# A change to a kernel

A Trainium2 kernel in raw Bass. Each change is traced through the code before it is run; then its result is given, and at the end why.

## The inputs

From the reference program:

~~~python
D_MODEL = 1024
BATCH = 1
SEQ = 512
DEPTH = 2
GRID_W = 64
CTX_LEN = 256
N_MIXERS = 2
N_MLA = (DEPTH + 1) // 2
N_HYENA = DEPTH // 2
MLA_HEADS = 16
QK_NOPE = 64
QK_ROPE = 32
QK_DIM = QK_NOPE + QK_ROPE
V_HEAD = 64
Q_LORA = 512
KV_LORA = 256
ROPE_THETA = 10000.0
Q_BLOCK = 128
HY_BANDS = 16
HY_POS_DIM = 1 + 2 * HY_BANDS
HY_FILTER_HIDDEN = 64
HY_DECAY_SLOW = math.log(100.0) / 1.5
HY_DECAY_FAST = math.log(100.0) / 0.3
HY_FILTER_INIT = 0.02
D_FF = 2816
EPS = 1e-6
F32 = jnp.float32
DEPTH_2 = 1
SSM_WIDTH = D_MODEL // 2
SSM_GROUP_SIZE = 16
SSM_GROUPS = SSM_WIDTH // SSM_GROUP_SIZE
SSM_STATE = 64
DT_MIN = 1e-3
DT_MAX = 1e-1
POOL_WIDTH = D_MODEL // 2
POOL_WINDOWS = (2, 4, 8, 16)
POOL_GROUPS = len(POOL_WINDOWS)
POOL_GROUP = POOL_WIDTH // POOL_GROUPS
N_IN = 2 * SSM_WIDTH + 2 * POOL_WIDTH + 2 * D_MODEL
_drawn_inputs = setup_inputs
def setup_inputs(seed=0):
    out = dict(first_inputs(seed))
    for name, value in second_inputs(seed + 1).items():
        if name != "x":
            out[name + "_2"] = value
    return out
def setup_inputs(seed=0):
    import zlib
    import numpy as np
    out = dict(_drawn_inputs(seed))
    spreads = {}
    factors = {'mla_g_q': 8.0,
     'hy_b_out': 8.0,
     'ffn_conv_b': 2.734,
     'b_in_2': 7.982,
     'ssm_log_dt_2': 45.384,
     'ssm_lam_re_2': 64.0,
     'ssm_lam_im_2': 38.432,
     'ssm_b_re_2': 54.736,
     'ssm_b_im_2': 58.968,
     'ssm_c_re_2': 56.36,
     'ssm_c_im_2': 55.88,
     'ssm_b_glu_2': 54.767}
    for name, (base, spread) in spreads.items():
        noise = np.random.default_rng([zlib.crc32(name.encode()), seed]).standard_normal(out[name].shape)
        drawn = base * np.exp(spread * noise) if base else spread * noise
        out[name] = jnp.asarray(drawn.astype(out[name].dtype))
    for name, factor in factors.items():
        out[name] = (out[name] * factor).astype(out[name].dtype)
    return out
~~~

## The kernel

This version passes the check below. Parts that the changes do not touch are left out, as marked.

~~~python
import math
from contextlib import ExitStack, contextmanager
import numpy as np
import concourse.bass as bass
from concourse import mybir
F32 = mybir.dt.float32
F32R = mybir.dt.float32r
ALU = mybir.AluOpType
ACT = mybir.ActivationFunctionType
AX = mybir.AxisListType
ds = bass.ds
P = 128
D = 1024
L = 512
LC = 256
LK = L + LC
KD = D // P
HEADS = 16
NOPE, ROPE, VH = 64, 32, 64
QL, KVL = 512, 256
DFF = 2816
KF = DFF // P
NUP = 2 * KF
# ... lines 24 to 26 left out
GRID_W = 64
# ... lines 28 to 41 left out
FIRST_TILE, CHUNKS = {}, {}
_t = 0
for _name, _count, _chunks in STAGES:
    FIRST_TILE[_name], CHUNKS[_name] = _t, _chunks
# ... lines 46 to 63 left out
def repeat(eng, count, *per):
    marks = [(t, k, t.n) for t, k in per]
    with eng.Fori(0, count) as i:
        for t, k, _ in marks:
            t.step = i * k
        yield i
    for t, k, n in marks:
        assert t.n - n == k, (t.n - n, k)
        t.step = 0
        t.n = n + k * count
def build(nc, a):
    with ExitStack() as ctx:
# ... lines 76 to 85 left out
        def sem(name):
            return ctx.enter_context(nc.semaphore(name))
        X = place("X", [P, KD, L], F32)
        HH = place("HH", [P, KD, L], F32R)
        HL = place("HL", [P, KD, L], F32R)
# ... lines 91 to 95 left out
        MODC = place("MODC", [P, 16], F32)
        SC = place("SC", [P, 128], F32)
        NMX = SC[:, 64:72]
        MACC = SC[:, 72:88]
        SUMS = SC[:, 88:96]
        RSUM = SC[:, 16:24]
        AB = place("AB", [P, 4, KD], F32)
        ONES = place("ONES", [P, P], F32)
        IDENT = place("IDENT", [P, P], F32)
# ... lines 105 to 109 left out
            def put(self, name, shape, dt=F32):
                t = place(name, shape, dt, at=self.at)
                self.at = (self.at + 4 * int(np.prod(shape[1:])) + 31) // 32 * 32
                return t
        r = Region()
        V = r.put("V", [P, 6, HEADS * VH])
        p_at = r.at
        PR = [r.put(f"PR{i}", [P, 4, LK]) for i in range(2)]
        pt_at = r.at
        PT = r.put("PT", [P, 6, L])
        KP = [r.put(f"KP{i}", [P, LK]) for i in range(2)]
        Q = [r.put(f"Q{i}", [P, L]) for i in range(2)]
        QTAB = r.put("QTAB", [P, L])
        CKH = r.put("CKH", [P, 2, LK], F32R)
        CKL = r.put("CKL", [P, 2, LK], F32R)
        CQH = r.put("CQH", [P, 4, L], F32R)
        CQL = r.put("CQL", [P, 4, L], F32R)
        MF = [Region(r.at - 4 * 8 * L + 4 * D * i).put(f"MF{i}", [P, D]) for i in range(4)]
# ... lines 128 to 135 stand in the diff
        HCH = r.put("HCH", [P, KD, LC], F32R)
        HCL = r.put("HCL", [P, KD, LC], F32R)
        KCOS = r.put("KCOS", [P // 2, L])
        KSIN = r.put("KSIN", [P, L])
        cc_at = r.at
        CCB = r.put("CCB", [P, D])
        CK32 = Region(cc_at).put("CK32", [P, 2, LK])
# ... lines 143 to 147 left out
        SSQA = r.put("SSQA", [P, LK])
        RTA = r.put("RTA", [P, LK])
# ... lines 150 to 230 left out
        PS = ctx.enter_context(nc.psum_tensor("PS", [P, 8, 512], F32))
        def bank(n, w=512):
            return PS[:, n, 0:w]
        def par(name, k=0, n=1):
            return PAR[:, COL[name] + k:COL[name] + k + n]
        def par_at(name, k):
            return PAR[:, ds(k + COL[name], 1)]
        tile_loaded = [sem(f"tile_loaded{i}") for i in range(2)]
        tile_hi = sem("tile_hi")
        tile_split = sem("tile_split")
# ... lines 241 to 248 stand in the diff
        S = {n: sem("s_" + n) for n in names}
        BY_POOL = (0, 2, 4, 6, 8, 10, 12, 13)
        FROM_ONE = "pt s_tr pv hid bmm cmm yev prd ml".split()
        NORMS = ["x0", "ctx", "cq", "ckx", "ckc", "ffn0", "hy", "ffn1", "fin", "n2", "fin2"]
        NTILES = dict(x0=8, ctx=8, cq=4, ckx=2, ckc=2, ffn0=8, hy=8, ffn1=8, fin=0, n2=8, fin2=0)
        NINDEX = {n: k for k, n in enumerate(NORMS)}
# ... lines 255 to 258 left out
        GAIN = dict(x0=lambda k: (AB[:, 0, k:k + 1], AB[:, 1, k:k + 1]),
# ... lines 260 to 275 left out
        def wide(b, w):
            return PS[:, b:b + 2, :].rearrange("p a n -> p (a n)")[:, 0:w]
        def sp_hyena(sp, ring):
            sp.dma_start(FW3[:, :], a["fw3"]).then_inc(S["hin"], 16)
            sp.dma_start(ADEC[:, :], a["decay"].partition_broadcast(P)).then_inc(S["hin"], 16)
# ... lines 281 to 285 left out
            sp.wait_ge(tile_done, FIRST_TILE["hyin"] + 24)
            sp.dma_start(G[:, :, :], a["idft"]).then_inc(S["g_in"], 16)
# ... lines 288 to 305 left out
        def pe_hyena(pe, linear, first_two, stat, mm3, chunk):
            def taps(c, n):
                pe.wait_ge(S["h2c"], n + 1)
                if not (isinstance(n, int) and n == 0):
                    pe.wait_ge(S["tap_read"], n)
# ... lines 311 to 314 left out
                m.then_inc(S["tapmm"], 1)
            def turn_values(c, tt):
                n = 4 * c + tt
                if n >= 2:
                    pe.wait_ge(S["utl"], n - 1)
# ... lines 320 to 322 left out
                m.then_inc(S["tv"], 1)
            def spectra(c, f):
# ... lines 325 to 328 left out
                if n >= 2:
                    pe.wait_ge(S["zd"], n - 1)
                for part, (xh, xl) in ((2, (PH, PL)), (3, (QH, QLO)), (0, (UTH, UTL)), (1, (UTH, UTL))):
# ... lines 332 to 334 left out
                    if part == 3:
                        m.then_inc(S["dft_h"], 1)
                m.then_inc(tile_done, 1)
            def back(c, ct):
                n = 4 * c + ct
                if n >= 2:
                    pe.wait_ge(S["iev"], n - 1)
# ... lines 342 to 344 left out
                m.then_inc(S["inv"], 1)
            stat("hy", SSQ)
            first_two("hyin", "hy")
            for j in range(2, 6):
                linear("hyin", j, HH, HL, (S["hev"], 0))
                if j == 2:
                    pe.wait_ge(S["hin"], 32)
# ... lines 352 to 357 left out
            pe.wait_ge(S["vp"], 8)
            for tt in range(4):
                turn_values(0, tt)
            pe.wait_ge(S["utl"], 4)
            pe.wait_ge(S["pql"], 4)
            for f in range(4):
                spectra(0, f)
            pe.wait_ge(S["zd"], 3)
            for k in range(4):
                taps(1, 4 + k)
                turn_values(1, k)
                if k == 0:
                    pe.wait_ge(S["zd"], 4)
# ... lines 371 to 388 left out
        def act_hyena(act, norm, squares, load_table):
            def window(n, c, tt, i=0):
                act.wait_ge(S["tap_read"], n)
                act.activation(WN[:, :], ADEC[:, 512 * c:512 * c + 512], ACT.Exp,
                               scale=par_at("tcol", tt)).then_inc(S["window"], 1)
# ... lines 394 to 396 left out
            def taken(j, i=0):
                jj, kind = j // 3, j % 3
# ... lines 399 to 401 left out
                act.activation(PB[j % 2][:, :], bank((OBASE["hyin"] + j) % 2), ACT.Identity,
                               bias=par_at("hbin", i * 2 + ((8, 16, 0)[kind] + jj)), scale=1.0
# ... lines 404 to 453 left out
        def dve_hyena(dve, norm, link, own, columns, sums_ready, add_squares):
# ... lines 455 to 462 left out
                dve.tensor_tensor(TG[:, :], bank(5), WN[:, :], ALU.mult).then_inc(S["tap_read"], 1)
# ... lines 464 to 467 left out
                dve.tensor_tensor(TF[:, :], TF[:, :], TG[:, :], ALU.subtract).then_inc(S["pq"], 1)
# ... lines 469 to 476 left out
            def short_conv(j, i=0):
                jj, kind = j // 3, j % 3
# ... lines 479 to 506 left out
                dve.tensor_tensor(Z[:, 4 + f, :], DT[2][:, :], DT[3][:, :], ALU.add).then_inc(S["zd"], 1)
# ... lines 508 to 511 left out
                dve.tensor_tensor(X1[:, n, :], VP[:, n, :], X1[:, n, :], ALU.mult).then_inc(S["iev"], 1)
# ... lines 513 to 518 left out
                dve.tensor_tensor(xt, xt, TN[j % 2][:, :], ALU.add).then_inc(S["resid"], 1)
# ... lines 520 to 711 left out
        def act_second(act, norm, squares, load_table):
# ... lines 713 to 741 left out
            for j in range(8):
# ... lines 743 to 753 left out
                act.activation(dst, bank((OBASE["in2a"] + j) % 2), ACT.Identity,
                               bias=par("bin2", 8 + j if j < 4 else j - 4), scale=1.0).then_inc(S["p2ev"], 1)
# ... lines 756 to 768 left out
            def scan_turn(i, last):
                def gate(j):
                    act.wait_ge(tile_done, i * 6 + (FIRST_TILE["in2b"] + j + 1))
                    src = bank((OBASE["in2b"] + j) % 2)
                    if j < 2:
                        act.activation(ZAB[:, ds(i + 4 * j, 1), :].rearrange("p a n -> p (a n)"), src, ACT.Silu,
                                       bias=par_at("bin2", i + (4 + 8 * j)), scale=1.0).then_inc(S["p2ev"], 1)
                    else:
                        k = 8 * (j // 4) + j % 2
                        act.activation(GAB[:, ds(i * 2 + k, 1), :].rearrange("p a n -> p (a n)"), src, ACT.Tanh,
                                       bias=SC[:, ds(i * 2 + (104 + k), 1)], scale=0.5).then_inc(S["p2ev"], 1)
# ... lines 780 to 812 left out
            for j in range(4):
# ... lines 814 to 816 left out
                act.activation(TS[j % 2][:, :], bank((OBASE["glu"] + j) % 2), ACT.Tanh, bias=HBG[:, j:j + 1],
                               scale=0.5).then_inc(S["sg"], 1)
# ... lines 819 to 834 left out
        def dve_second(dve, norm, link, own, reduce_angle, add_squares, sums_ready):
# ... lines 836 to 849 left out
            dve.tensor_copy(SC[:, 10:11], ONES[:, 0:1]).then_inc(S["radd"], 1)
# ... lines 851 to 985 left out
            for k in range(2):
                dve.tensor_copy(SC[:, 8 + k:9 + k], ONES[:, 0:1]).then_inc(S["burd"], 1)
# ... lines 988 to 993 left out
            def lo(out, src, hi, sem):
                dve.tensor_tensor(out, src, hi.bitcast(F32), ALU.subtract).then_inc(sem, 1)
            def gated_pool(g):
                dve.wait_ge(*((S["pmm"], g + 1) if g < 3 else (tile_done, FIRST_TILE["poolw"] + 1)))
# ... lines 998 to 1023 left out
            with repeat(dve, 4, (own, 2)) as i:
                for j in range(2):
# ... lines 1026 to 1029 left out
                    dve.wait_ge(tile_done, n + (FIRST_TILE["branch"] + 1))
# ... lines 1031 to 1037 left out
            with dve.Fori(0, 4) as i:
                for j in range(2):
                    n = i * 2 + j
                    dve.wait_ge(tile_done, n + (FIRST_TILE["out2"] + 1))
                    dve.scalar_tensor_tensor(tile_of(X, n), bank((OBASE["out2"] + j) % 2), 0.5, tile_of(X, n),
                                             ALU.mult, ALU.add).then_inc(S["resid"], 1)
                    add_squares(40 + j, j, i, 2)
            dve.wait_ge(S["radd"], 48)
# ... lines 1046 to 1053 left out
        def _(sp):
            def ring(stage, w, j, i=0, per=0):
                t = FIRST_TILE[stage] + j
                n = CHUNKS[stage] * P
                if t >= 2:
                    sp.wait_ge(tile_split, i * per + (t - 1))
                sp.dma_start(RAW[t % 2][:, 0:n],
                             w[ds(i * per + j, 1), :, :].rearrange("a p n -> p (a n)")
                             ).then_inc(tile_loaded[t % 2], 16)
# ... lines 1063 to 1069 left out
            for j in range(16):
# ... lines 1071 to 1075 left out
                if j == 3:
                    sp.dma_start(X[:, :, :], a["x"]).then_inc(S["x_in"], 16)
# ... lines 1078 to 1080 left out
            ring("dq", a["wdq"], 0)
            ring("dq", a["wdq"], 1)
            ring("dq", a["wdq"], 2)
            ring("dq", a["wdq"], 3)
            for j in range(3):
                ring("kv", a["wdkv"], j)
# ... lines 1087 to 1103 stand in the diff
            for l in range(2):
                with sp.Fori(0, KF) as i:
                    for j in range(2):
                        ring(f"up{l}", a[f"wup{l}"], j, i, 2)
                with sp.Fori(0, 4) as i:
                    for j in range(4):
                        ring(f"down{l}", a[f"wdn{l}"], j, i, 4)
                if l == 0:
                    sp_hyena(sp, ring)
            sp_second(sp, ring)
            for k in range(KD):
                sp.wait_ge(S["oready"], k + 1)
                sp.dma_start(a["out"][:, k:k + 1, :], X[:, k:k + 1, :]).then_inc(S["out_done"], 16)
            sp.wait_ge(S["out_done"], 16 * KD)
        @block.gpsimd
        def _(pool):
            pool.memset(ONES[:, :], 1.0).then_inc(S["pchain"], 1)
            pool.memset(SC[:, 0:1], EPS).then_inc(S["pchain"], 1)
            pool.memset(IDENT[:, :], 0.0).then_inc(S["pchain"], 1)
            for k, name in enumerate(FROM_ONE):
                pool.memset(SC[:, 32 + k:33 + k], 0.0).then_inc(S[name], 1)
            pool.wait_ge(S["pchain"], 3)
            pool.affine_select(out=IDENT[:, :], in_=IDENT[:, :], compare_op=ALU.not_equal, fill=1.0,
                               base=0, pattern=[[-1, P]], channel_multiplier=1).then_inc(S["consts"], 1)
            def split(stage, j, i=0, per=0):
                t = FIRST_TILE[stage] + j
                n = CHUNKS[stage] * P
                s = t % 2
# ... lines 1132 to 1138 stand in the diff
                pool.tensor_tensor(WL[s][:, 0:n], RAW[s][:, 0:n], WH[s][:, 0:n].bitcast(F32),
                                   ALU.subtract).then_inc(tile_split, 1)
            pool.wait_ge(S["silu_c"], 2)
            for n, j in enumerate(BY_POOL):
                pool.wait_ge(S[f"first_in{j % 4}"], 16 * (j // 4 + 1))
                if n >= 3:
                    pool.wait_ge(S["ctx_sum"], n - 2)
                pool.tensor_tensor(MX[n % 3][:, :], MF[j % 4][:, :], CCB[:, :], ALU.mult).then_inc(S["ctx_mul"], 1)
# ... lines 1147 to 1158 stand in the diff
                        split(f"up{l}", j, i, 2)
                with pool.Fori(0, 8) as i:
                    for j in range(2):
                        split(f"down{l}", j, i, 2)
                if l == 0:
                    pool_hyena(pool, split)
            pool_second(pool, split)
        @block.tensor
        def _(pe):
            def stat(name, ssq, w=L):
# ... lines 1169 to 1171 left out
                    pe.wait_ge(S["sqrt"], n)
                pe.matmul(bank(7, w), ONES[:, :], ssq[:, 0:w], start=True, stop=True
                          ).then_inc(S["stat"], 1)
            def mm3(out, wh, wl, xh, xl, first, last):
                pe.matmul(out, wh, xh, start=first, stop=False)
                pe.matmul(out, wh, xl, start=False, stop=False)
# ... lines 1178 to 1184 stand in the diff
                for h in range(tiles):
                    t = FIRST_TILE[stage] + j * tiles + h
                    pe.wait_ge(tile_split, i * (per * tiles) + (t + 1))
                    for k in range(kn):
# ... lines 1189 to 1194 stand in the diff
            def first_two(stage, norm):
                t = FIRST_TILE[stage]
                pe.wait_ge(tile_split, t + 2)
                for step in range(KD + KD // 2):
                    for j, k in ((0, step), (1, step - KD // 2)):
# ... lines 1200 to 1203 left out
                        m = mm3(bank((OBASE[stage] + j) % 2), *chunk((t + j) % 2, k), HH[:, k, :], HL[:, k, :],
                                k == 0, k == KD - 1)
                        if k == KD - 1:
                            m.then_inc(tile_done, 1)
            pe.wait_ge(S["filt_in"], 64)
            pe.matmul(PS[0:HID_F, 2, :], FW1[:, :], ZT[:, :], start=True, stop=True).then_inc(S["fmm"], 1)
# ... lines 1210 to 1215 left out
            pe.matmul(PS[0:HID_F, 3, :], FW2[:, :], FA[:, :], start=True, stop=True).then_inc(S["fmm"], 1)
# ... lines 1217 to 1225 left out
            for j in range(3):
# ... lines 1227 to 1229 left out
                pe.wait_ge(*((S["ckv_ev"], 2 * j - 1) if j else (S["cq_sq"], 3)))
                for k in range(KD):
                    m = mm3(bank(b % 2), *chunk(t % 2, k), HH[:, k, :], HL[:, k, :], k == 0, k == KD - 1)
                m.then_inc(S["kv_x"], 1)
                b += 1
                pe.wait_ge(*((S["ckv_ev"], 2 * j) if j else (S["cq_sq"], 4)))
# ... lines 1236 to 1239 left out
                m.then_inc(tile_done, 1)
# ... lines 1241 to 1245 left out
            for j in range(2):
                t = FIRST_TILE["uv"] + j
                pe.wait_ge(tile_split, t + 1)
                for m6 in range(6):
# ... lines 1250 to 1253 left out
                    pe.wait_ge(*((S["krot"], 2 + 4 * n) if n < 2 else (S["v_ev"], n - 1)))
                    for k in range(2):
                        wh = WH[t % 2][:, 512 * k:512 * k + 512]
                        wl = WL[t % 2][:, 512 * k:512 * k + 512]
                        kh = CKH[:, k, m6 * P:(m6 + 1) * P]
                        kl = CKL[:, k, m6 * P:(m6 + 1) * P]
                        pe.matmul(bank(b % 2), kh, wh, start=k == 0, stop=False)
                        pe.matmul(bank(b % 2), kh, wl, start=False, stop=False)
                        m = pe.matmul(bank(b % 2), kl, wh, start=False, stop=k == 1)
                    if m6 < 5:
# ... lines 1264 to 1340 stand in the diff
            for l in range(2):
                if l == 1:
                    pe_hyena(pe, linear, first_two, stat, mm3, chunk)
                stat(f"ffn{l}", SSQ)
                first_two(f"up{l}", f"ffn{l}")
                with pe.Fori(0, KF - 1) as i:
                    for j in range(2):
                        linear(f"up{l}", 2 + j, HH, HL, (S["zc"], NUP * l), i, 2)
                for j in range(2):
                    pe.wait_ge(S["zc"], NUP * (l + 1) - 1 + j)
                    linear(f"down{l}", j, HIDH, HIDL, (S["resid"], RBASE[f"down{l}"]), kn=11, tiles=2,
                           hidden=KF * l if j == 0 else None)
                with pe.Fori(0, 3) as i:
                    for j in range(2):
                        linear(f"down{l}", 2 + j, HIDH, HIDL, (S["resid"], RBASE[f"down{l}"]), i, 2, kn=11, tiles=2)
            pe_second(pe, linear, first_two, stat, mm3, chunk)
        @block.scalar
        def _(act):
# ... lines 1359 to 1362 left out
            act.dma_start(QTAB[:, :], a["qtab"]).then_inc(S["tab_in"], 16)
# ... lines 1364 to 1371 left out
            def norm(name, dst, w, dn, rt, tn, tm, shift=0):
                if name != "x0":
                    root(name, w, dn, rt)
                for k in range(NTILES[name]):
                    g = NBASE[name] + k
                    _, bias = GAIN[name](k)
# ... lines 1378 to 1380 left out
                    if bias is None:
                        act.copy(out, src).then_inc(S["nh"], 1)
                    else:
                        act.activation(out, src, ACT.Identity, bias=bias, scale=1.0).then_inc(S["nh"], 1)
# ... lines 1385 to 1398 left out
            def context_sums(lo, hi):
                for n in range(lo, hi):
                    act.wait_ge(S["ctx_mul"], n + 1)
                    act.activation(MX[n % 3][:, :], MX[n % 3][:, :], ACT.Identity,
                                   accum_out=MODC[:, BY_POOL[n]:BY_POOL[n] + 1]).then_inc(S["ctx_sum"], 1)
# ... lines 1404 to 1412 left out
            for j in range(4):
                if j == 2:
                    norm("ctx", HCH, LC, D, RTA, TA, TB)
                act.wait_ge(tile_done, FIRST_TILE["dq"] + j + 1)
                act.copy(C32[:, j, :], bank((OBASE["dq"] + j) % 2)).then_inc(S["cq_ev"], 1)
                if j >= 2:
                    act.wait_ge(S["cq_add"], j - 1)
                act.activation(MX[j % 2][:, 0:L], bank((OBASE["dq"] + j) % 2), ACT.Square
                               ).then_inc(S["cq_sq"], 1)
            for j in range(2):
                b = OBASE["kv"] + 2 * j
                act.wait_ge(S["kv_x"], j + 1)
                act.copy(CK32[:, j, 0:L], bank(b % 2)).then_inc(S["ckv_ev"], 1)
                act.wait_ge(tile_done, FIRST_TILE["kv"] + j + 1)
                act.copy(CK32[:, j, L:LK], bank((b + 1) % 2, LC)).then_inc(S["ckv_ev"], 1)
                if j == 0:
                    norm("cq", CQH, L, QL, RTA, TA, TB)
# ... lines 1430 to 1433 left out
            norm("ckx", CKH, L, KVL, RTA, TA, TB)
            norm("ckc", CKH, LC, KVL, RTA, TA, TB, shift=L)
            act.wait_ge(S["nl"], NBASE["ckc"] + 2)
            for n in range(12):
                if n % 6 < 5:
                    act.wait_ge(S["proj"], 5 * (n // 6) + n % 6 + 1)
                else:
                    act.wait_ge(tile_done, FIRST_TILE["uv"] + n // 6 + 1)
# ... lines 1442 to 1493 stand in the diff
                if n >= 2:
                    act.wait_ge(S["radd"], i * per + (n - 1))
                act.activation(SQ[j % 2][:, :], X[:, ds(i * per + j, 1), :].rearrange("p a n -> p (a n)"),
                               ACT.Square).then_inc(S["rsq"], 1)
            def ffn_up(l, i):
                n = KF * l
                t = FIRST_TILE[f"up{l}"]
                for half, buf in ((0, ZA), (1, ZG)):
                    act.wait_ge(tile_done, i * 2 + (t + half + 1))
# ... lines 1503 to 1505 left out
                    act.activation(buf[:, :], bank((OBASE[f"up{l}"] + half) % 2), ACT.Identity,
                                   scale=par_at("fcw", i + (l * 3 * NUP + NUP + KF * half)),
                                   bias=par_at("fcb", i + c)).then_inc(S["za"], 1)
# ... lines 1509 to 1533 left out
        def _(dve):
            own = Tally(S["dchain"])
            def link(ins):
                v = own.up()
                ins.then_inc(S["dchain"], 1)
                dve.wait_ge(S["dchain"], v)
# ... lines 1540 to 1542 left out
            def norm(name, src, dst_h, dst_l, w, rt, tn, tm, shift=0):
                if name != "x0":
                    inverse(name, w, rt)
                def low(k):
                    g = NBASE[name] + k
                    _, bias = GAIN[name](k)
                    t = (tn + tm)[k % 4][:, 0:w]
                    hi = dst_h[:, k, shift:shift + w].bitcast(F32)
# ... lines 1551 to 1604 left out
            dve.tensor_copy(SC[:, 2:3], ONES[:, 0:1]).then_inc(S["ab"], 1)
# ... lines 1606 to 1608 left out
            for j in range(4):
                dve.wait_ge(S["cq_sq"], j + 1)
                if j == 0:
                    ins = dve.tensor_copy(SSQA[:, 0:L], MX[0][:, 0:L])
                else:
                    dve.wait_ge(S["cq_add"], j)
                    ins = dve.tensor_tensor(SSQA[:, 0:L], SSQA[:, 0:L], MX[j % 2][:, 0:L], ALU.add)
                ins.then_inc(S["cq_add"] if j < 3 else S["ssq"], 1)
            norm("cq", C32, CQH, CQL, L, RTA, TA, TB)
            filter_layer(1)
            dve.wait_ge(S["ckv_ev"], 4)
# ... lines 1620 to 1622 left out
            dve.tensor_copy(SC[:, 3:4], ONES[:, 0:1]).then_inc(S["ssq"], 1)
            hi = slice(P // 2, P)
            dve.wait_ge(S["tab_in"], 48)
            dve.wait_ge(S["fsin"], 3)
            dve.wait_ge(S["kv_x"], 3)
            b = OBASE["kv"] + 4
            dve.tensor_tensor(K1[hi, :], PS[0:P // 2, b % 2, :], KCOS[:, :], ALU.mult).then_inc(S["krot"], 1)
            dve.tensor_tensor(C32[hi, 0, :], PS[hi, b % 2, :], KSIN[hi, :], ALU.mult).then_inc(S["krot"], 1)
            dve.wait_ge(S["krot"], 2)
            for hb in range(2):
                dve.tensor_tensor(KP[hb][hi, 0:L], K1[hi, :], C32[hi, 0, :], ALU.add).then_inc(S["krot"], 1)
            dve.wait_ge(tile_done, FIRST_TILE["kv"] + 3)
            for hb in range(2):
                dve.tensor_copy(KP[hb][hi, L:LK], PS[0:P // 2, (b + 1) % 2, 0:LC]).then_inc(S["krot"], 1)
            norm("ckx", CK32, CKH, CKL, L, RTA, TA, TB)
            dve.tensor_copy(SC[:, 4:5], ONES[:, 0:1]).then_inc(S["ssq"], 1)
            norm("ckc", CK32, CKH, CKL, LC, RTA, TA, TB, shift=L)
            def mod_rows(j, i=0, per=0, column=0):
                dve.wait_ge(S[f"mod_in{j % 2}"], i * (8 * per) + 16 * (j // 2 + 1))
                dve.tensor_tensor_reduce(MR[j % 2][:, :], MR[j % 2][:, :], CB[:, :], 1.0, 0.0,
                                         ALU.mult, ALU.add, MACC[:, column:column + 1]
                                         ).then_inc(S["mod_used"], 1)
# ... lines 1645 to 1672 stand in the diff
                dve.wait_ge(S["ohi"], i * per + (h + 1))
# ... lines 1674 to 1710 stand in the diff
            dve.wait_ge(S["modx"], 8)
            link(dve.tensor_tensor(MOD[:, 16:96], MOD[:, 16:96], par("modb", 16, 80), ALU.add))
            def residual(stage, j, layer, i=0, per=0, tiles=1, gate=2):
                n = RBASE[stage] + j
                t = FIRST_TILE[stage] + j * tiles + tiles - 1
                xt = X[:, ds(i * per + j, 1), :].rearrange("p a n -> p (a n)")
                dve.wait_ge(tile_done, i * (per * tiles) + (t + 1))
                dve.scalar_tensor_tensor(xt, bank((OBASE[stage] + j) % 2),
                                         MOD[:, ds(i * per + (48 * layer + KD * gate + j), 1)], xt,
                                         ALU.mult, ALU.add).then_inc(S["resid"], 1)
                add_squares(n, j, i, per)
            def add_squares(n, j, i, per):
                dve.wait_ge(S["rsq"], i * per + (n + 1))
                if n or per:
                    dve.wait_ge(S["radd"], i * per + n)
                dve.tensor_tensor(SSQ[:, :], SSQ[:, :], SQ[j % 2][:, :], ALU.add).then_inc(S["radd"], 1)
# ... lines 1727 to 1750 left out
            def sums_ready():
                dve.tensor_copy(SC[:, 3:4], ONES[:, 0:1]).then_inc(S["ssq"], 1)
# ... lines 1753 to 1759 left out
            dve.wait_ge(S["radd"], 8)
            sums_ready()
            for l in range(2):
# ... lines 1763 to 1771 left out
                dve.wait_ge(S["radd"], RBASE[f"down{l}"] + 8)
# ... lines 1773 to 1776 left out
def constants():
# ... lines 1778 to 1784 left out
    inv = (10000.0 ** (-np.arange(0, half, 2, dtype=np.float64) / half)).astype(f4)
    row = np.repeat(np.arange(L // GRID_W, dtype=f4), GRID_W)
# ... lines 1787 to 1796 left out
    turn = (tt[:, None] * (2 * ff[None, :] + 1)) % (4 * L)
# ... lines 1798 to 1808 left out
def tiles(w):
# ... lines 1810 to 1830 left out
    g["whead"] = np.concatenate([uq, tiles(x["mla_w_uk"][0])], axis=2)
    g["wo"] = tiles(x["mla_w_o"][0])
# ... lines 1833 to 1878 left out
~~~

## The check

Each version is built for the chip and then run in the instruction-level simulator with its race detector on. The run must end, and the outputs must be finite and agree with the reference within bounds. A version can fail by a data race, a semaphore race, a deadlock, NaN or inf, wrong values, a read of memory that it has not written, or a refusal by the build. The simulator fills memory that was never written with NaN and refuses most reads of bytes that still belong to an earlier tile.

## Change 1, to the kernel above

~~~diff
--- before.py
+++ after.py
@@ -128,8 +128,7 @@
         MX = [Region(r.at - 4 * 8 * L - 4 * 4 * LK + 4 * D * i).put(f"MX{i}", [P, D]) for i in range(3)]
         MR = [r.put(f"MR{i}", [P, D]) for i in range(2)]
         CB = r.put("CB", [P, D])
-        VC = r.put("VC", [P, 6, P])
-        DG = [r.put(f"DG{i}", [P, 4, P]) for i in range(2)]
+        VC = [r.put(f"VC{i}", [P, 6, P]) for i in range(2)]
         r = Region(p_at)
         CTX = r.put("CTX", [P, KD, LC])
         hc_at = r.at
@@ -241,8 +240,8 @@
         tile_done = sem("tile_done")
         names = """par_in x_in ctx_in c_in cc_in first_in0 first_in1 first_in2 first_in3 mod_in0 mod_in1 tab_in
             filt_in consts silu_c mod_used ctx_mul ctx_sum modx ab ssq stat sqrt nt nh nl xsq fmm fa fsin cq_ev
-            cq_sq cq_add radd kv_x ckv_ev krot v_ev proj qready kready vc s_ready smax sexp s_tr pt diag pv ohi
-            olo resid rsq hin g_in hev hz vp tapmm tap_read window pq pqh pql tv uth utl dft_h hcopy zd inv iev
+            cq_sq cq_add radd kv_x ckv_ev krot v_ev proj qready kready vc s_ready smax sexp s_tr pt pv ohi
+            olo rcp pnorm resid rsq hin g_in hev hz vp tapmm tap_read window pq pqh pql tv uth utl dft_h hcopy zd inv iev
             yhi ylo h2c za zc silu hid hidh hidl s5_in tvec_in s5a s5d bbd bt_mm bt_ev cbd p2ev pool plh pll uac
             ccp bmm burd gv ph tr sn prd srd cmm yev gel yh yl pmm ybf ybh ybl sg yaf yah yal amm mev mrg mh ml
             fin oready dchain achain pchain out_done""".split()
@@ -1087,17 +1086,17 @@
             for j in range(2):
                 ring("uv", a["wuv"], j)
             ring("heads", a["whead"], 0)
+            ring("heads", a["whead"], 1)
             with sp.Fori(0, 3) as i:
                 for jj in range(2):
-                    ring("heads", a["whead"], 1 + jj, i, 2)
+                    ring("heads", a["whead"], 2 + jj, i, 2)
                     for m in range(11):
                         j = 16 + 11 * jj + m
                         mod_load(j, i, 22, after=i * 22 + (j - 1))
-            ring("heads", a["whead"], 7)
+            ring("wo", a["wo"], 0)
+            ring("wo", a["wo"], 1)
             for m in range(14):
                 mod_load(82 + m, after=82 + m - 1)
-                if m % 4 == 3 and m < 8:
-                    ring("wo", a["wo"], m // 4)
             with sp.Fori(0, 3) as i:
                 for j in range(2):
                     ring("wo", a["wo"], 2 + j, i, 2)
@@ -1132,7 +1131,8 @@
                 if t >= 2:
                     pool.wait_ge(tile_done, i * per + (t - 1))
                 pool.wait_ge(tile_loaded[s], i * (8 * per) + 16 * (t // 2 + 1))
-                pool.tensor_tensor(SC[0:1, 100:101], ONES[0:1, 0:1], ONES[0:1, 0:1], ALU.add)
+                if per:
+                    pool.tensor_tensor(SC[0:1, 100:101], ONES[0:1, 0:1], ONES[0:1, 0:1], ALU.add)
                 pool.tensor_scalar(WH[s][:, 0:n], RAW[s][:, 0:n], 1.0, 0.0, ALU.mult, ALU.add
                                    ).then_inc(tile_hi, 1)
                 pool.wait_ge(tile_hi, i * per + (t + 1))
@@ -1147,12 +1147,27 @@
             for st, n in (("dq", 4), ("kv", 3), ("uv", 2)):
                 for j in range(n):
                     split(st, j)
-            with pool.Fori(0, 4) as i:
+            def normalise(h):
+                for qt in range(4):
+                    c = (4 * h + qt) % 8
+                    pool.wait_ge(S["rcp"], 4 * h + qt + 1)
+                    pool.tensor_scalar(PR[h % 2][:, qt, :], PR[h % 2][:, qt, :], RSUM[:, c:c + 1], None, ALU.mult
+                                       ).then_inc(S["pnorm"], 1)
+            split("heads", 0)
+            split("heads", 1)
+            normalise(0)
+            for p in range(7):
+                normalise(2 * p + 1)
+                if p < 6:
+                    split("heads", 2 + p)
+                else:
+                    split("wo", 0)
+                normalise(2 * p + 2)
+            normalise(15)
+            split("wo", 1)
+            with pool.Fori(0, 3) as i:
                 for j in range(2):
-                    split("heads", j, i, 2)
-            with pool.Fori(0, 4) as i:
-                for j in range(2):
-                    split("wo", j, i, 2)
+                    split("wo", 2 + j, i, 2)
             for l in range(2):
                 with pool.Fori(0, KF) as i:
                     for j in range(2):
@@ -1178,7 +1193,7 @@
                 return pe.matmul(out, wl, xh, start=False, stop=last)
             def chunk(s, k):
                 return WH[s][:, k * P:(k + 1) * P], WL[s][:, k * P:(k + 1) * P]
-            def linear(stage, j, xh, xl, evac, i=0, per=0, kn=KD, tiles=1, hidden=None):
+            def linear(stage, j, xh, xl, evac, i=0, per=0, kn=KD, tiles=1, hidden=None, heads=False):
                 bk = (OBASE[stage] + j) % 2
                 if per or j >= 2:
                     pe.wait_ge(evac[0], i * per + (evac[1] + j - 1))
@@ -1189,6 +1204,8 @@
                         kk = h * kn + k
                         if hidden is not None:
                             pe.wait_ge(S["hidl"], hidden + kk + 1)
+                        if heads:
+                            pe.wait_ge(S["olo"], 2 * k + 2)
                         m = mm3(bank(bk), *chunk(t % 2, k), xh[:, kk, :], xl[:, kk, :],
                                 kk == 0, kk == tiles * kn - 1)
                     m.then_inc(tile_done, 1)
@@ -1264,77 +1281,83 @@
                         m.then_inc(S["proj"], 1)
                     else:
                         m.then_inc(tile_done, 1)
-            def project(p, i=0, per=0):
+            def project_keys(p, i=0, per=0):
                 t = FIRST_TILE["heads"] + p
-                s = t % 2
                 pe.wait_ge(tile_split, i * per + (t + 1))
-                for hb in range(2):
-                    if p and not hb:
-                        pe.wait_ge(S["vc"], i * per + p)
-                    for k in range(4):
-                        m = mm3(bank(4 + hb), *chunk(s, 4 * hb + k), CQH[:, k, :], CQL[:, k, :], k == 0, k == 3)
+                for c, (lo, hi) in enumerate(((0, L), (L, LK))):
+                    for k in range(2):
+                        m = mm3(bank(6 + c, hi - lo), *chunk(t % 2, 8 + k), CKH[:, k, lo:hi], CKL[:, k, lo:hi],
+                                k == 0, k == 1)
                     m.then_inc(S["proj"], 1)
-                for c, (lo, hi) in enumerate(((0, L), (L, LK))):
-                    pe.wait_ge(S["qready"], i * (2 * per) + (2 * p + 1 + c))
-                    for k in range(2):
-                        m = mm3(bank(4 + c, hi - lo), *chunk(s, 8 + k), CKH[:, k, lo:hi], CKL[:, k, lo:hi],
-                                k == 0, k == 1)
-                    m.then_inc(S["proj"] if c == 0 else tile_done, 1)
-            def scores(h, i=0, per=0):
+            def project_query(h, i=0, per=0):
+                t = FIRST_TILE["heads"] + h // 2
+                if h >= 2:
+                    pe.wait_ge(S["olo"], i * per + (h - 2))
+                for k in range(4):
+                    m = mm3(bank(4 + (h + 1) % 2), *chunk(t % 2, 4 * (h % 2) + k), CQH[:, k, :], CQL[:, k, :],
+                            k == 0, k == 3)
+                m.then_inc(*((tile_done, 1) if h % 2 else (S["proj"], 1)))
+            def score(h, qt, i=0, per=0):
                 hb = h % 2
-                pe.wait_ge(S["qready"], i * per + (h + 1))
-                pe.wait_ge(S["kready"], i * (2 * per) + 4 * (h // 2 + 1))
+                if qt == 0:
+                    pe.wait_ge(S["qready"], i * per + (h + 1))
+                    pe.wait_ge(S["kready"], i * (2 * per) + 4 * (h // 2 + 1))
+                g = 4 * h + qt
+                if g >= 2:
+                    pe.wait_ge(S["sexp"], i * (4 * per) + (g - 1))
+                b = 2 * (qt % 2)
+                pe.matmul(bank(b), Q[hb][:, qt * P:(qt + 1) * P], KP[hb][:, 0:L], start=True, stop=True)
+                pe.matmul(bank(b + 1, LC), Q[hb][:, qt * P:(qt + 1) * P], KP[hb][:, L:LK],
+                          start=True, stop=True).then_inc(S["s_ready"], 1)
+            def turn(h, kt, i=0, per=0):
+                if kt == 0:
+                    pe.wait_ge(S["pnorm"], i * (4 * per) + 4 * (h + 1))
+                if kt < 2 and h % 2 and h < 15:
+                    pe.wait_ge(S["kready"], i * (2 * per) + (4 * (h // 2 + 2) - 2 + 2 * kt))
+                pe.wait_ge(S["pt"], i * (6 * per) + (6 * h + max(kt - 1, 0)) + 1)
                 for qt in range(4):
-                    g = 4 * h + qt
-                    if g >= 2:
-                        pe.wait_ge(S["sexp"], i * (4 * per) + (g - 1))
-                    b = 2 * (qt % 2)
-                    pe.matmul(bank(b), Q[hb][:, qt * P:(qt + 1) * P], KP[hb][:, 0:L], start=True, stop=True)
-                    pe.matmul(bank(b + 1, LC), Q[hb][:, qt * P:(qt + 1) * P], KP[hb][:, L:LK],
-                              start=True, stop=True).then_inc(S["s_ready"], 1)
-            def attend(h, i=0, per=0):
-                hb = h % 2
-                v = slice(VH * hb, VH * hb + VH)
-                pe.wait_ge(S["diag"], i * (4 * per) + 4 * (h + 1))
-                def turn(kt):
-                    pe.wait_ge(S["pt"], i * (6 * per) + (6 * h + max(kt - 1, 0)) + 1)
-                    for qt in range(4):
-                        m = pe.matmul(PS[:, 6 + kt % 2, qt * P:(qt + 1) * P],
-                                      PR[hb][:, qt, kt * P:(kt + 1) * P], DG[hb][:, qt, :],
-                                      start=True, stop=True)
-                    m.then_inc(S["s_tr"], 1)
-                def value(kt):
-                    pe.wait_ge(S["pt"], i * (6 * per) + (6 * h + kt + 1) + 1)
-                    m = pe.matmul(PS[v, 4 + hb, :], VC[:, kt, v], PT[:, kt, :], start=kt == 0, stop=kt == 5)
-                    if kt == 5:
-                        m.then_inc(S["pv"], 1)
-                turn(0)
-                turn(1)
-                pe.wait_ge(S["vc"], i * (per // 2) + (h // 2 + 1))
-                pe.wait_ge(S["kready"], i * (2 * per) + (4 * min(h // 2 + 2, 8) - 2 + 2 * hb))
-                for kt in range(6):
-                    value(kt)
-                    if kt + 2 < 6:
-                        turn(kt + 2)
+                    m = pe.transpose(PS[:, 6 + kt % 2, qt * P:(qt + 1) * P],
+                                     PR[h % 2][:, qt, kt * P:(kt + 1) * P], IDENT[:, :])
+                m.then_inc(S["s_tr"], 1)
+            def value(h, kt, i=0, per=0):
+                v = slice(VH * (h % 2), VH * (h % 2) + VH)
+                if kt == 0:
+                    pe.wait_ge(S["vc"], i * (per // 2) + (h // 2 + 1))
+                    pe.wait_ge(S["qready"], i * per + min(h + 2, 16))
+                pe.wait_ge(S["pt"], i * (6 * per) + (6 * h + kt + 1) + 1)
+                m = pe.matmul(PS[v, 4 + h % 2, :], VC[h // 2 % 2][:, kt, v], PT[:, kt, :], start=kt == 0, stop=kt == 5)
+                if kt == 5:
+                    m.then_inc(S["pv"], 1)
+            def head(h, i=0, per=0):
+                turn(h, 0, i, per)
+                turn(h, 1, i, per)
+                for qt in range(4):
+                    if h < 15:
+                        score(h + 1, qt, i, per)
+                    value(h, qt, i, per)
+                    if qt < 3:
+                        turn(h, qt + 2, i, per)
+                    else:
+                        turn(h, 5, i, per)
+                value(h, 4, i, per)
+                value(h, 5, i, per)
+                if h < 14:
+                    if h % 2 == 0:
+                        project_keys(h // 2 + 1, i, per // 2)
+                    project_query(h + 2, i, per)
             pe.wait_ge(S["v_ev"], 12)
-            project(0)
-            scores(0)
-            def pair(p, i=0, per=0):
-                scores(2 * p + 1, i, 2 * per)
-                project(p + 1, i, per)
-                attend(2 * p, i, 2 * per)
-                scores(2 * p + 2, i, 2 * per)
-                attend(2 * p + 1, i, 2 * per)
+            project_keys(0)
+            project_query(0)
+            project_query(1)
+            for qt in range(4):
+                score(0, qt)
             with pe.Fori(0, 3) as i:
-                pair(0, i, 2)
-                pair(1, i, 2)
-            pair(6)
-            scores(15)
-            attend(14)
-            attend(15)
-            pe.wait_ge(S["olo"], HEADS)
+                for h in range(4):
+                    head(h, i, 4)
+            for h in range(12, 16):
+                head(h)
             for j in range(2):
-                linear("wo", j, HH, HL, (S["resid"], 0))
+                linear("wo", j, HH, HL, (S["resid"], 0), heads=j == 0)
             with pe.Fori(0, 3) as i:
                 for j in range(2):
                     linear("wo", 2 + j, HH, HL, (S["resid"], 0), i, 2)
@@ -1442,52 +1465,47 @@
                 act.copy(V[:, n % 6, 512 * (n // 6):512 * (n // 6) + 512], bank((OBASE["uv"] + n) % 2)
                          ).then_inc(S["v_ev"], 1)
             def keys(p, i=0, per=0):
-                act.wait_ge(S["proj"], i * (3 * per) + (10 + 3 * p + 3))
-                for hb in range(2):
-                    act.copy(KP[hb][0:NOPE, 0:L], PS[NOPE * hb:NOPE * hb + NOPE, 4, :]
-                             ).then_inc(S["kready"], 1)
-                act.wait_ge(tile_done, i * per + (FIRST_TILE["heads"] + p + 1))
-                for hb in range(2):
-                    act.copy(KP[hb][0:NOPE, L:LK], PS[NOPE * hb:NOPE * hb + NOPE, 5, 0:LC]
-                             ).then_inc(S["kready"], 1)
-            def exps(h, i=0, per=0, turned_first=None):
-                if per or h >= 2:
+                for c, (lo, hi) in enumerate(((0, L), (L, LK))):
+                    act.wait_ge(S["proj"], i * (3 * per) + (10 + 3 * p + 1 + c))
+                    for hb in range(2):
+                        act.copy(KP[hb][0:NOPE, lo:hi], PS[NOPE * hb:NOPE * hb + NOPE, 6 + c, 0:hi - lo]
+                                 ).then_inc(S["kready"], 1)
+            def exponential(h, qt, i=0, per=0):
+                if h >= 2:
                     act.wait_ge(S["s_tr"], i * (6 * per) + 6 * (h - 1) + 1)
-                for qt in range(4):
-                    if qt == 3 and turned_first is not None:
-                        turn_copy(turned_first, 0, i, per)
-                    act.wait_ge(S["smax"], i * (4 * per) + (4 * h + qt + 1))
-                    act.activation(PR[h % 2][:, qt, :], wide(2 * (qt % 2), LK), ACT.Exp,
-                                   bias=NMX[:, (4 * h + qt) % 8:(4 * h + qt) % 8 + 1], scale=1.0,
-                                   accum_out=SUMS[:, (4 * h + qt) % 8:(4 * h + qt) % 8 + 1]
-                                   ).then_inc(S["sexp"], 1)
+                c = (4 * h + qt) % 8
+                act.wait_ge(S["smax"], i * (4 * per) + (4 * h + qt + 1))
+                act.activation(PR[h % 2][:, qt, :], wide(2 * (qt % 2), LK), ACT.Exp, bias=NMX[:, c:c + 1], scale=1.0,
+                               accum_out=SUMS[:, c:c + 1]).then_inc(S["sexp"], 1)
             def turn_copy(h, kt, i=0, per=0):
                 act.wait_ge(S["s_tr"], i * (6 * per) + (6 * h + kt + 1) + 1)
                 if kt == 0:
                     act.wait_ge(S["pv"], i * per + h + 1)
                 act.copy(PT[:, kt, :], bank(6 + kt % 2)).then_inc(S["pt"], 1)
-            def turned(h, i=0, per=0, first=0):
-                for kt in range(first, 6):
-                    turn_copy(h, kt, i, per)
+            def out_hi(h, i=0, per=0):
                 v = slice(VH * (h % 2), VH * (h % 2) + VH)
                 act.wait_ge(S["pv"], i * per + (h + 1) + 1)
                 act.copy(HH[v, ds(i * (per // 2) + h // 2, 1), :].rearrange("p a n -> p (a n)"),
                          PS[v, 4 + h % 2, :]).then_inc(S["ohi"], 1)
-            def pair(p, i=0, per=0):
-                exps(2 * p + 1, i, 2 * per)
-                keys(p + 1, i, per)
-                turned(2 * p, i, 2 * per)
-                exps(2 * p + 2, i, 2 * per, 2 * p + 1)
-                turned(2 * p + 1, i, 2 * per, 1)
+            def head(h, i=0, per=0):
+                turn_copy(h, 0, i, per)
+                for kt in range(1, 6):
+                    turn_copy(h, kt, i, per)
+                    if kt < 5 and h < 15:
+                        exponential(h + 1, kt - 1, i, per)
+                if h < 14 and h % 2 == 0:
+                    out_hi(h, i, per)
+                    keys(h // 2 + 1, i, per // 2)
+                else:
+                    out_hi(h, i, per)
             keys(0)
-            exps(0)
+            for qt in range(4):
+                exponential(0, qt)
             with act.Fori(0, 3) as i:
-                pair(0, i, 2)
-                pair(1, i, 2)
-            pair(6)
-            exps(15)
-            turned(14)
-            turned(15)
+                for h in range(4):
+                    head(h, i, 4)
+            for h in range(12, 16):
+                head(h)
             def squares(stage, j, i=0, per=0):
                 n = RBASE[stage] + j
                 act.wait_ge(S["resid"], i * per + (n + 1))
@@ -1645,28 +1663,26 @@
             def mod_store(j, n, i=0, per=0):
                 dve.wait_ge(S["mod_used"], i * per + (16 + j + n))
                 dve.tensor_copy(MOD[:, ds(i * per + (16 + j), n)], MACC[:, 0:n]).then_inc(S["modx"], 1)
-            def queries(p, i=0, per=0):
-                for hb in range(2):
-                    dve.wait_ge(S["proj"], i * (3 * per) + (10 + 3 * p + 1 + hb))
-                    dve.tensor_tensor(Q[hb][:, :], bank(4 + hb), QTAB[:, :], ALU.mult).then_inc(S["qready"], 1)
-            def maxes(h, i=0, per=0, between=None):
-                for qt in range(4):
-                    dve.wait_ge(S["s_ready"], i * (4 * per) + (4 * h + qt + 1))
-                    c = (4 * h + qt) % 8
-                    dve.tensor_reduce(NMX[:, c:c + 1], wide(2 * (qt % 2), LK), AX.X, ALU.max, negate=True
-                                      ).then_inc(S["smax"], 1)
-                    if qt == 1 and between is not None:
-                        between()
+            def query(h, i=0, per=0):
+                if h % 2:
+                    dve.wait_ge(tile_done, i * (per // 2) + (FIRST_TILE["heads"] + h // 2 + 1))
+                else:
+                    dve.wait_ge(S["proj"], i * (3 * per // 2) + (10 + 3 * (h // 2) + 3))
+                dve.tensor_tensor(Q[h % 2][:, :], bank(4 + (h + 1) % 2), QTAB[:, :], ALU.mult
+                                  ).then_inc(S["qready"], 1)
+            def maximum(h, qt, i=0, per=0):
+                c = (4 * h + qt) % 8
+                dve.wait_ge(S["s_ready"], i * (4 * per) + (4 * h + qt + 1))
+                dve.tensor_reduce(NMX[:, c:c + 1], wide(2 * (qt % 2), LK), AX.X, ALU.max, negate=True
+                                  ).then_inc(S["smax"], 1)
+            def inverse_sum(h, qt, i=0, per=0):
+                c = (4 * h + qt) % 8
+                dve.wait_ge(S["sexp"], i * (4 * per) + (4 * h + qt + 1))
+                dve.reciprocal(RSUM[:, c:c + 1], SUMS[:, c:c + 1]).then_inc(S["rcp"], 1)
             def value_copy(p, i=0, per=0):
-                dve.wait_ge(S["pv"], i * (2 * per) + 2 * p + 1)
-                dve.tensor_copy(VC[:, :, :], V[:, :, ds(i * (P * per) + P * p, P)]).then_inc(S["vc"], 1)
-            def diagonals(h, i=0, per=0):
-                dve.wait_ge(S["sexp"], i * (4 * per) + 4 * (h + 1))
-                c = 4 * (h % 2)
-                link(dve.reciprocal(RSUM[:, c:c + 4], SUMS[:, c:c + 4]))
-                for qt in range(4):
-                    dve.tensor_scalar(DG[h % 2][:, qt, :], IDENT[:, :], RSUM[:, c + qt:c + qt + 1], None, ALU.mult
-                                      ).then_inc(S["diag"], 1)
+                if p >= 2:
+                    dve.wait_ge(S["pv"], i * (2 * per) + 2 * p - 2 + 1)
+                dve.tensor_copy(VC[p % 2][:, :, :], V[:, :, ds(i * (P * per) + P * p, P)]).then_inc(S["vc"], 1)
             def out_lo(h, i=0, per=0):
                 v = slice(VH * (h % 2), VH * (h % 2) + VH)
                 at = (v, ds(i * (per // 2) + h // 2, 1), slice(None))
@@ -1674,37 +1690,46 @@
                 dve.tensor_tensor(HL[at].rearrange("p a n -> p (a n)"), PS[v, 4 + h % 2, :],
                                   HH[at].rearrange("p a n -> p (a n)").bitcast(F32),
                                   ALU.subtract).then_inc(S["olo"], 1)
+            def head(h, rows, i=0, per=0):
+                def row(k):
+                    if k < len(rows):
+                        mod_rows(rows[k], i, 11 * per // 2, rows[k] % 11)
+                if h < 15:
+                    maximum(h + 1, 0, i, per)
+                    row(0)
+                    for qt in range(1, 4):
+                        maximum(h + 1, qt, i, per)
+                        inverse_sum(h + 1, qt - 1, i, per)
+                        row(qt)
+                    inverse_sum(h + 1, 3, i, per)
+                if h % 2 == 1 and h < 13:
+                    value_copy(h // 2 + 2, i, per // 2)
+                row(4)
+                out_lo(h, i, per)
+                row(5)
+                if h < 14:
+                    query(h + 2, i, per)
             def pair(p, i=0, per=0):
                 m = 11 * p
-                two = 11 * per
-                value_copy(p, i, per)
-                maxes(2 * p + 1, i, 2 * per, lambda: mod_rows(m, i, two, 0))
-                for k in range(1, 3):
-                    mod_rows(m + k, i, two, k)
-                queries(p + 1, i, per)
-                diagonals(2 * p + 1, i, 2 * per)
-                for k in range(3, 8):
-                    mod_rows(m + k, i, two, k)
-                maxes(2 * p + 2, i, 2 * per, lambda: mod_rows(m + 8, i, two, 8))
-                out_lo(2 * p, i, 2 * per)
-                diagonals(2 * p + 2, i, 2 * per)
-                for k in range(9, 11):
-                    mod_rows(m + k, i, two, k)
-                out_lo(2 * p + 1, i, 2 * per)
-                mod_store(m, 11, i, two)
+                head(2 * p, range(m, m + 6), i, 2 * per)
+                head(2 * p + 1, range(m + 6, m + 11), i, 2 * per)
+                mod_store(m, 11, i, 11 * per)
                 dve.wait_ge(S["modx"], i * per + (p + 1))
-            queries(0)
-            maxes(0)
-            diagonals(0)
-            with repeat(dve, 3, (own, 4)) as i:
+            value_copy(0)
+            value_copy(1)
+            query(0)
+            query(1)
+            for qt in range(4):
+                maximum(0, qt)
+                if qt:
+                    inverse_sum(0, qt - 1)
+            inverse_sum(0, 3)
+            with repeat(dve, 3) as i:
                 pair(0, i, 2)
                 pair(1, i, 2)
             pair(6)
-            value_copy(7)
-            maxes(15)
-            diagonals(15)
-            out_lo(14)
-            out_lo(15)
+            head(14, ())
+            head(15, ())
             for n in range(3):
                 mod_rows(77 + n, column=n)
             mod_store(77, 3)
~~~

### Trace

1. Hunks in order.
 - Buffers: `VC` becomes two slots of [P,6,P]; `DG` goes.
 - Semaphores: `diag` goes; `rcp` and `pnorm` come.
 - SP: "heads" 1 is loaded before the loop, the loop loads 2..7, and "wo" 0 and 1 are loaded before the last 14 `mod_load` calls.
 - Pool `split`: the dummy add runs only with `per`.
 - Pool: `normalise(h)` scales `PR` in place by `RSUM`, interleaved with splits; the "wo" loop is shortened.
 - PE `linear`: a `heads` flag adds waits on `olo`.
 - PE: keys go to banks 6/7, queries to 4+(h+1)%2, scores to 0..3, turns to 6/7 as transposes with `IDENT`, values to 4+h%2.
 - ACT: `keys`, `exponential`, `out_hi`, `head`.
 - DVE: `query`, `maximum`, `inverse_sum`, `value_copy`, `head`, with a new start order.

2. Space. Before, VC 3072 + DG 2*2048 = 7168 bytes; after, 2*3072 = 6144. It shrinks, so this closes.

3. Tile stream. The stages dq 4, kv 3, uv 2 put heads at tile 9 and wo at 17. `split("heads", 2+p)` has t = 11+p and waits `tile_done` ≥ 10+p, reached by `project_query(2p+1)`. For p=0 that is the PE prologue; for p=5 it is 15, at the end of head 9, before `normalise(12)` is needed. `split("wo", 0)`, t=17, waits 16, from `project_query(13)` at the end of head 11. On SP, "heads" 4 follows the load of row 21, which needs about row 19 used; DVE uses it in head 3, and the split stands after `normalise(5)`. "wo" 1 waits `tile_split` ≥ 17, the split of heads 7 after `normalise(11)`; row 66 is used only in head 12. No cycle.

4. `proj` counts. uv leaves 10. Keys p give 10+3p+1 and +2, the even query +3, the odd query `tile_done`. ACT waits `10 + 3 * p + 1 + c`; DVE waits `10 + 3 * (h // 2) + 3`. The loop terms are 6 per trip of four heads on both sides. They match, also for h=12..15 with per=0.

5. Banks 4 and 5. Does `project_query(3)` overwrite head 0's values in bank 4? It waits `olo` ≥ 1, which covers head 0. `value(1, 0)` waits `qready` ≥ 3, so bank 5 holds a query already read. Head 15 has no new query before it: bank 5 last held head 13. `turn(15, 0)` waits `pnorm` 64, which needs `rcp` of head 15, issued on DVE after `out_lo(13)`; the Trainium skill's PSUM page gives VectorE a strict FIFO queue. Ordered.

6. Banks 6 and 7. `project_keys(1)` follows `value(0, 5)`, which waits `pt` ≥ 7, i.e. six copies beyond the initial one. `turn(1, 0)` waits `kready` ≥ 6 and `turn(1, 1)` waits 8, matching two copies per bank. Old `KP` is read by `score(1, *)`, issued before `project_keys(1)`; its `proj` signal covers those reads.

7. `PR`, `SUMS`, `RSUM`. `exponential(2, 0)` waits `s_tr` ≥ 7: the initial one plus head 0's six turns. Those turns waited `pnorm` 4, hence `rcp` 4. So PR[0], SUMS 0..3 and RSUM 0..3 are free. The pool op reads and writes SBUF only, which is legal. `IDENT` is written by the pool's `affine_select`; the `consts` waits are in omitted lines, so nothing is rested on them.

8. Interleave of one head. PE `score(h+1, 2)` needs exp 0; ACT does copy 1 and then exp 0. `score(h+1, 3)` needs exp 1, which follows copy 2, whose turn 2 is issued after value 0. DVE `inverse_sum(h+1, 1)` precedes `maximum(h+1, 3)` and needs exp 1, hence only maximum 1. No deadlock.

9. The new DVE start order is `value_copy(0)`, `value_copy(1)`, `query(0)`. The new body is `if p >= 2: dve.wait_ge(S["pv"], ...)` followed by `dve.tensor_copy(VC[p % 2][:, :, :], V[:, :, ds(...)])`. For p = 0 and 1 there is no wait at all. Who writes `V`? ACT does: `act.copy(V[:, n % 6, ...], bank(...)).then_inc(S["v_ev"], 1)`, twelve times. Question: has DVE met anything that follows those writes?

10. Before the change, `queries(0)`, `maxes(0)` and `diagonals(0)` ran before the first `value_copy`. `queries(0)` waited `proj` ≥ 11, and PE raised `proj` past 10 only after `pe.wait_ge(S["v_ev"], 12)`. That chain ordered V's writes before the copy. In the new order `query(0)`, with its wait on `proj` ≥ 13, stands after both copies.

11. What DVE does just before the copies is `norm("ckx", ...)`, an `ssq` signal, `norm("ckc", ..., shift=L)`, and then only function definitions down to `value_copy(0)`. The `norm` waits concern statistics, high parts and DVE's own low parts. They cannot imply uv copies: ACT begins the V copies only after `act.wait_ge(S["nl"], NBASE["ckc"] + 2)`, and `nl` marks the low parts that DVE makes in that same norm. So DVE reaches `value_copy(0)` about when `nl` lets ACT start its `V` copies. The two copies read V[:, 0:6, 0:128] and [128:256]; ACT's n = 0..5 write V[:, n, 0:512]. The same bytes are read on DVE and written on ACT with nothing between.

12. Consequence. DVE's read normally comes first, while PE still has matmuls for key tiles to run. VC[0] and VC[1] then hold unwritten or older bytes, and no later copy repairs pairs 0 and 1. NaN could follow, but the unordered pair exists on every schedule.

13. Remaining places. `value_copy(2)` waits `pv` ≥ 3: heads 0 and 1 done, so VC[0] is free. `linear("wo", 0)` waits `olo` up to 16. `repeat(dve, 3)` tracks no tally, and `pair` uses no `link`. These close.

14. Weighing. The counts, banks and deadlock order hold. The one fault is the first two value copies, moved ahead of the waits that ordered them after ACT's writes to `V`. The race detector should name this as an unordered read and write of SBUF. Reading never-written bytes, or NaN later on, is the rival way to meet the same fault.

Verdict before the run: it fails with a data race (chance of passing: 4 in 100).

### Result

The version read memory that it had not written, or went out of bounds.

~~~text
RuntimeError: Attempt to read data for sbuf tensor V_66 (id: 23) accessed memory that's potentially conflicting with
  - TA0_99 (line 85, 
~~~

## Trying a fix

Steps 9 to 12 found it: the refused read of `V_66` (id 23) is a `value_copy` before ACT's writes. Those bytes still belong to `TA0_99`, the norm's tile; its cut entry gives line 85. DVE needs `v_ev` at 12 before both copies.

~~~diff
--- before.py
+++ after.py
@@ -1716,4 +1716,5 @@
                 mod_store(m, 11, i, 11 * per)
                 dve.wait_ge(S["modx"], i * per + (p + 1))
+            dve.wait_ge(S["v_ev"], 12)
             value_copy(0)
             value_copy(1)
~~~

`v_ev` starts at zero and rises once for each of ACT's twelve copies, so both reads now follow all of `V`. PE's uv matmuls need only `krot` from DVE, raised before this wait, so no cycle appears. No count or space changes. The remaining risk is a later fault that the early stop hid, for instance PE's new read of `IDENT`, whose ordering rests on left-out lines; the printed bank and semaphore counts agree. Chance of passing: 83 in 100.

The patched version passed the check.

The run confirms that a wait for all twelve copies into `V` closes the refused read; the patched version was not run on a chip. The patch cures the fault, with more order than needed: both copies read columns below 256, which the first six ScalarE copies write. A wait at 6 would order both copies, though that was not run. "PE's uv matmuls need only `krot` from DVE" is false: their operand `kl = CKL[...]` holds low parts made on DVE, before the wait. PE's own wait for those parts is not among the printed lines, so the argument against a cycle rests partly on left-out code; the pass shows that no deadlock followed in the simulator.

## Why change 1 failed

The deciding rule is printed with the check: most reads of bytes that still belong to an earlier tile are refused. The reader is one of the first two `value_copy` calls: in the printed code only they read `V` with no wait on its writers, and the patch adds nothing but a wait in front of them. The cut message does not show which of the two it was.

A chip could be harmed too (not run). The Trainium skill's architecture overview says engines are independent unless a semaphore orders them, so `VC` could take stale temporaries for heads 0 to 3.

The trace in hindsight. Steps 9 to 12 found the real cause; step 14 ranked its symptoms wrongly. It says "The race detector should name this as an unordered read and write of SBUF" and so expected a race report before a report on the bytes read.

The printed code pointed the other way. Step 11 had already noted that ScalarE starts its `V` copies only after `nl`, which VectorE raises just before its own read, and step 12 said "DVE's read normally comes first". At that moment nothing has yet been written through `V`, and the check's own text lists such a read as a failure. The overlay with `TA0` comes only from the message.

Step 12's "the unordered pair exists on every schedule" does not decide which report comes first. The patched version leaves the lines of steps 3 to 8 as they were and passed the check; the pass alone does not prove each of their counts.

To carry over. When a read moves ahead of a wait that covered its source's writer, even through another engine, trace that chain again and name what now orders the two. Where the read can run before the write, the simulator may refuse it, as bytes that still belong to an earlier tile, before it reports a race.
